# Four-layer residual trunk with gated convolution, forget-gated attention and short-convolution mixers

A Trainium2 kernel in Tile, and a series of changes to it. Each change is traced through the code, then its result is given.

The kernel carries `xs`, eight [128, 512] residual tiles, through layers A, B, C and A; each layer projects in, mixes, and projects back through `out_projection`. In the projections and the attention products the operands are split into an `F32R` high and low part, and three matmul passes per product accumulate in PSUM. `Plan` records every operation with the buffers that it reads and writes, and `trace` then simulates the engines and emits the operations sorted by start time. Large intermediates share 68 slots of tag `big`, of which the plan counts 67, while weight stages and PSUM tags are rings in which a new tile depends on the users of the tile whose place it takes. The framework adds the semaphores from the real accesses in the emitted order.

## The inputs

The reference program's inputs, by name, type and shape:

~~~text
x: float32 [1, 512, 1024]
a_norm: float32 [2, 1024]
a_w_in: float32 [2, 1024, 6144]
a_conv_w: float32 [2, 31, 2048]
a_conv_b: float32 [2, 2048]
a_ln_g: float32 [2, 2048]
a_ln_b: float32 [2, 2048]
a_w_out: float32 [2, 2048, 1024]
b_norm: float32 [1, 1024]
b_w_in: float32 [1, 1024, 8208]
b_f_bias: float32 [1, 16]
b_q_norm: float32 [1, 128]
b_k_norm: float32 [1, 128]
b_w_out: float32 [1, 2048, 1024]
c_norm: float32 [1, 1024]
c_w_in: float32 [1, 1024, 8192]
c_conv_w: float32 [1, 3, 2048]
c_w_out: float32 [1, 2048, 1024]
~~~

## The kernel

This version passes the check below.

~~~python
import heapq
from contextlib import ExitStack
import numpy as np
import concourse.bass as bass
import concourse.tile as tile
from concourse import mybir
from concourse._compat import with_exitstack
from concourse.masks import make_identity
F32 = mybir.dt.float32
F32R = mybir.dt.float32r
AF = mybir.ActivationFunctionType
A = mybir.AluOpType
P = 128
T = 512
D = 1024
ND = D // P
E = 2048
NE = E // P
HD = 128
KC = 31
EPS = 1e-6
NEG = -1e30
LAYERS = ("A", "B", "C", "A")
LAG = 9
POOL_TAPS = (0, 7, 7, 7, 7, 7, 7, 7, 7, 7, 7, 7, 7, 7, 9, 7)
PE_TILES = {0: (7, 12, 15), 3: (7, 12, 15)}
NP = 4
NL = (KC - 1 + NP - 1) // NP + 1
_VEC = {}
_n = 0
for _name, _w in (
    ("norm0", ND), ("norm1", ND), ("norm2", ND), ("norm3", ND),
    ("conv_w0", NE * KC), ("conv_w3", NE * KC),
    ("conv_b0", NE), ("conv_b3", NE),
    ("ln_g0", NE), ("ln_g3", NE), ("ln_b0", NE), ("ln_b3", NE),
    ("c_conv", NE * 3), ("q_norm", 1), ("k_norm", 1), ("f_bias", 1),
):
    _VEC[_name] = (_n, _w)
    _n += _w
NV = _n
def a_order():
    order = []
    for i in range(NE + LAG):
        if i < NE:
            order += [("val", i), ("gate", i)]
        if i >= LAG:
            order.append(("z", i - LAG))
    return order
def in_order(kind):
    if kind == "A":
        at = {"val": 0, "gate": NE, "z": 2 * NE}
        return [at[n] + i for n, i in a_order()]
    if kind == "B":
        return ["f"] + [n * NE + h for h in range(NE) for n in range(4)]
    return [n * NE + i for i in range(NE) for n in (0, 2, 1, 3)]
N_CHUNKS = sum(len(in_order(k)) + 16 for k in LAYERS)
LN_EXP = "natural_log_exp_and_others"
TABLES = {AF.Ln: LN_EXP, AF.Exp: LN_EXP, AF.Sigmoid: "sigmoid_and_others",
          AF.Silu: "silu_and_others"}
class Buf:
    def __init__(self, ring, make, slot):
        self.ring, self.make, self.slot = ring, make, slot
        self.writer, self.readers, self.used = None, [], []
        self.tile, self.left = None, 0
    def __call__(self):
        if self.tile is None:
            self.tile = self.make()
        return self.tile
class Op:
    __slots__ = ("engines", "fn", "prio", "table", "deps", "after", "unmet", "ready", "start",
                 "bufs", "new", "urgent")
class Plan:
    LATENCY = 0.15
    SLACK = 0.9
    SWITCH = 1.3
    WINDOW = 80
    LOOK, SPARE, SOON = 500, 4, 0.3
    def __init__(self, n_slots):
        self.ops, self.rings, self.n_slots = [], {}, n_slots
    def buf(self, make, ring=None, n=1, slot=False):
        b = Buf(None, make, slot)
        if ring is not None:
            tiles = self.rings.setdefault(ring, [])
            if len(tiles) >= n:
                b.ring = tiles[-n]
            tiles.append(b)
        return b
    def op(self, engines, fn, r=(), w=(), boost=0, table=None):
        o = Op()
        o.engines, o.fn, o.prio, o.table = engines, fn, len(self.ops) + boost, table
        o.urgent = boost <= -2000 and "dma" not in engines
        o.deps, o.after, o.bufs, o.new = set(), [], [], []
        me = len(self.ops)
        for b in r:
            assert b.writer is not None
            o.deps.add(b.writer)
            b.readers.append(me)
        for b in w:
            if b.writer is None:
                o.new.append(b)
                if b.ring is not None:
                    o.deps.update(b.ring.used)
            else:
                o.deps.add(b.writer)
            o.deps.update(b.readers)
            b.writer, b.readers = me, []
        for b in {id(b): b for b in (*r, *w)}.values():
            b.used.append(me)
            b.left += 1
            o.bufs.append(b)
        o.deps.discard(me)
        self.ops.append(o)
        return me
    def trace(self, switch):
        ops = self.ops
        for n, o in enumerate(ops):
            o.unmet, o.ready = len(o.deps), 0.0
            for d in o.deps:
                ops[d].after.append(n)
        free = {}
        waiting, able = {}, {}
        for o in ops:
            for e in o.engines:
                free.setdefault(e, 0.0)
                waiting.setdefault(e, [])
                able.setdefault(e, [])
        def admit(n):
            for e in ops[n].engines:
                heapq.heappush(waiting[e], (ops[n].ready, n))
        done = [False] * len(ops)
        for n, o in enumerate(ops):
            if not o.unmet:
                admit(n)
        slots = [0.0] * self.n_slots
        table = None
        order = []
        first = 0
        for _ in range(len(ops)):
            best = None
            while done[first]:
                first += 1
            for e in free:
                t = free[e]
                w, a = waiting[e], able[e]
                a[:] = [x for x in a if not done[x[1]]]
                while w and done[w[0][1]]:
                    heapq.heappop(w)
                pick = None
                while True:
                    while w and w[0][0] <= t:
                        n = heapq.heappop(w)[1]
                        if not done[n]:
                            a.append((ops[n].prio, n))
                    a.sort()
                    soon = [(ops[n].prio, n) for ready, n in w[:4]
                            if ready <= t + self.SOON and not done[n] and ops[n].urgent]
                    for prio, n in sorted(a + soon):
                        o = ops[n]
                        need = sum(b.slot for b in o.new)
                        spare = self.SPARE if n > first else 0
                        if n > first + self.LOOK or need + spare > len(slots):
                            continue
                        start = max(t, o.ready)
                        if need:
                            start = max(start, sorted(slots)[need - 1])
                        late = start + (self.SWITCH if e == "act" and o.table
                                        and o.table != table else 0.0)
                        if pick is None or (late < pick[0] - 0.05
                                            and prio < pick[2] + self.WINDOW):
                            pick = (late, start, prio if pick is None else pick[2], n)
                        if pick[0] <= t or o.urgent:
                            break
                    if pick or not w:
                        break
                    t = max(t, w[0][0])
                if pick and (best is None or pick[1] < best[0]):
                    best = (pick[1], e, pick[3])
            start, e, n = best
            o = ops[n]
            if e == "act" and o.table and o.table != table:
                table = o.table
                start += self.SWITCH
            end = start + o.engines[e]
            o.start = start
            free[e] = end
            done[n] = True
            order.append((n, e))
            for b in o.new:
                if b.slot:
                    slots.sort()
                    slots.pop(0)
            for b in o.bufs:
                b.left -= 1
                if b.slot and not b.left:
                    slots.append(end)
            for m in o.after:
                p = ops[m]
                p.unmet -= 1
                late = 0.0
                if len(p.engines) > 1 or e not in p.engines:
                    late = self.LATENCY + (self.SLACK if "pe" in p.engines else 0.0)
                p.ready = max(p.ready, end + late)
                if not p.unmet:
                    admit(m)
        order.sort(key=lambda x: (ops[x[0]].start, x[0]))
        table = None
        for n, e in order:
            o = ops[n]
            if o.table and o.table != table:
                table = o.table
                switch(table)
            o.fn(e)
@with_exitstack
def trunk(ctx: ExitStack, tc: tile.TileContext, x, w, vec, pw, out):
    nc = tc.nc
    eng = {"dve": nc.vector, "act": nc.scalar, "pool": nc.gpsimd, "pe": nc.tensor}
    N_SLOTS = 68
    AHEAD = 3
    keep = ctx.enter_context(tc.tile_pool(name="keep", bufs=1))
    big = ctx.enter_context(tc.tile_pool(name="big", bufs=1))
    stage = ctx.enter_context(tc.tile_pool(name="stage", bufs=1))
    ps = ctx.enter_context(tc.tile_pool(name="ps", bufs=1, space=bass.MemoryType.PSUM))
    scratch = ctx.enter_context(tc.tile_pool(name="scratch", bufs=1, space=bass.MemoryType.DRAM))
    plan = Plan(N_SLOTS - 1)
    PSUM_BUFS = {"mm": 3, "acc": 2, "tr": 1, "sum": 1, "o": 1}
    count = [0]
    def name_(s):
        count[0] += 1
        return f"{s}_{count[0]}"
    def slot(name, dt=F32, ring=(None, 1)):
        n = name_(name)
        return plan.buf(lambda: big.tile([P, T], dt, tag="big", name=n, bufs=N_SLOTS), *ring,
                        slot=True)
    def psum(tag, name):
        n, k = name_(name), PSUM_BUFS[tag]
        return plan.buf(lambda: ps.tile([P, T], F32, tag=tag, name=n, bufs=k), "ps_" + tag, k)
    def small(name, n, dt=F32):
        nm = name_(name)
        return plan.buf(lambda: keep.tile([P, n], dt, name=nm))
    def width(s):
        return T if s is None else s.stop - s.start
    def of(b, s):
        return b() if s is None else b()[:, s]
    def dve_time(n, fast=False):
        return 0.16 + n * (0.52e-3 if fast else 1.042e-3)
    def pe_time(n):
        return max(0.108, 0.0105 + n * 0.4225e-3)
    def act(dst, src, func, s=None, d=None, scale=None, bias=None, accum=None, table=None,
            boost=0, cost=None):
        d = s if d is None else d
        reads, kw = [src], {}
        t = 0.17 + 0.835e-3 * width(s)
        for key, val in (("scale", scale), ("bias", bias)):
            if isinstance(val, tuple):
                reads.append(val[0])
                t += 0.07
        writes = [dst] + ([accum[0]] if accum else [])
        def fn(e):
            for key, val in (("scale", scale), ("bias", bias)):
                if val is not None:
                    kw[key] = val[0]()[:, val[1]] if isinstance(val, tuple) else val
            if accum:
                kw["accum_out"] = accum[0]()[:, accum[1]]
            if func is None:
                nc.scalar.copy(of(dst, d), of(src, s))
            else:
                nc.scalar.activation(of(dst, d), of(src, s), func, **kw)
        plan.op({"act": cost or t}, fn, reads, writes, boost, table or TABLES.get(func))
    def col(c):
        return slice(c, c + 1)
    def tt(engines, dst, a, b, op, s=None, d=None, sb=None, boost=0, after=()):
        d = s if d is None else d
        sb = s if sb is None else sb
        n = width(s)
        cost = {"dve": dve_time(n), "pool": 0.14 + 2.2e-3 * n}
        def fn(e):
            eng[e].tensor_tensor(of(dst, d), of(a, s), of(b, sb), op)
        plan.op({e: cost[e] for e in engines}, fn, [a, b, *after], [dst], boost)
    def stt(dst, a, scalar, b, op0, op1, s=None, d=None, boost=0, b_f32r=False):
        d = s if d is None else d
        reads = [a, b] + ([scalar[0]] if isinstance(scalar, tuple) else [])
        def fn(e):
            c = scalar[0]()[:, scalar[1]] if isinstance(scalar, tuple) else scalar
            bb = of(b, d)
            nc.vector.scalar_tensor_tensor(of(dst, d), of(a, s), c,
                                           bb.bitcast(F32) if b_f32r else bb, op0, op1)
        t = dve_time(width(s)) + (0.06 if isinstance(scalar, tuple) else 0)
        plan.op({"dve": t}, fn, reads, [dst], boost)
    def ts(dst, a, s1, op0, s2=None, op1=None, s=None, boost=0):
        def fn(e):
            c1, c2 = (v[0]()[:, v[1]] if isinstance(v, tuple) else v for v in (s1, s2))
            if op1 is None:
                nc.vector.tensor_scalar(of(dst, s), of(a, s), c1, None, op0)
            else:
                nc.vector.tensor_scalar(of(dst, s), of(a, s), c1, c2, op0, op1)
        reads = [a] + [v[0] for v in (s1, s2) if isinstance(v, tuple)]
        plan.op({"dve": dve_time(width(s), True)}, fn, reads, [dst], boost)
    def memset(b, value, s=None, engine="pool"):
        plan.op({engine: 0.2}, lambda e: eng[e].memset(of(b, s), value), w=[b])
    def lo_part(engines, hi, src, name, s=None, d=None, boost=0, lo=None):
        d = s if d is None else d
        lo = lo or slot(name, F32R)
        n = width(s)
        cost = {"dve": dve_time(n), "pool": 0.14 + 2.2e-3 * n}
        def fn(e):
            eng[e].tensor_tensor(of(lo, d), of(src, s), of(hi, d).bitcast(F32), A.subtract)
        plan.op({e: cost[e] for e in engines}, fn, [src, hi], [lo], boost)
        return lo
    def split(src, name, engines, s=None, boost=0):
        hi = slot(f"{name}_hi", F32R)
        act(hi, src, None, s=s, boost=boost)
        return hi, lo_part(engines, hi, src, f"{name}_lo", s=s, boost=boost)
    def mms(jobs, dst, cost, reads, boost=0):
        def fn(e):
            for o, a, b, start, stop in jobs():
                nc.tensor.matmul(o, a, b, start=start, stop=stop)
        plan.op({"pe": cost}, fn, reads, dst, boost)
    vt = small("vt", NV)
    vt_late = plan.buf(vt)
    n_norm = len(LAYERS) * ND
    xs = [small(f"x{d}", T) for d in range(ND)]
    plan.op({"dma": 2.0}, lambda e: nc.sync.dma_start(vt()[:, :n_norm], vec[:, :n_norm]), w=[vt])
    def v(name, i=0, n=1):
        at, _ = _VEC[name]
        return (vt if at < n_norm else vt_late), slice(at + i, at + i + n)
    raw_ring, parts, state = {}, {}, {"load": 0, "split": 0, "at": 0}
    lo_engines = {"now": ("pool",)}
    def load_chunk():
        n = state["load"]
        b = plan.buf(lambda: stage.tile([P, 1024], F32, tag="w_raw", name=f"w_raw{n}",
                                        bufs=AHEAD), "w_raw", AHEAD)
        plan.op({"dma": 1.5}, lambda e: nc.sync.dma_start(b(), w[n]), w=[b], boost=-4000 if n >= AHEAD else 0)
        raw_ring[n] = b
        state["load"] += 1
    def split_chunk():
        n = state["split"]
        raw = raw_ring.pop(n)
        hi, lo = (plan.buf(lambda t=t: stage.tile([P, 1024], F32R, tag=t, name=f"{t}{n}",
                                                  bufs=AHEAD + 1), t, AHEAD + 1)
                  for t in ("w_hi", "w_lo"))
        act(hi, raw, None, cost=1.03, boost=-600)
        cost = {"dve": 1.7, "pool": 2.4}
        def fn(e):
            eng[e].tensor_tensor(lo(), raw(), hi().bitcast(F32), A.subtract)
        plan.op({e: cost[e] for e in lo_engines["now"]}, fn, [raw, hi], [lo], boost=-300)
        parts[n] = hi, lo
        state["split"] += 1
    def chunk():
        while state["split"] < min(N_CHUNKS, state["at"] + AHEAD + 1):
            while state["load"] < min(N_CHUNKS, state["split"] + AHEAD):
                load_chunk()
            split_chunk()
        while state["load"] < min(N_CHUNKS, state["split"] + AHEAD):
            load_chunk()
        state["at"] += 1
        return parts.pop(state["at"] - 1)
    plan.op({"act": 0.1}, lambda e: None, table=LN_EXP)
    load_chunk()
    for d in range(ND):
        plan.op({"dma": 0.8}, lambda e, d=d: nc.sync.dma_start(xs[d](), x[d]), w=[xs[d]])
    while state["load"] < AHEAD:
        load_chunk()
    plan.op({"dma": 2.0}, lambda e: nc.sync.dma_start(vt()[:, n_norm:], vec[:, n_norm:]),
            w=[vt_late])
    ones_d, ones_e, ones_h = small("ones_d", P), small("ones_e", P), small("ones_h", P)
    ones_hr = small("ones_hr", P, F32R)
    eps_t, one = small("eps_t", 1), small("one", 1)
    ident, mask = small("ident", P), small("mask", T)
    gq = small("gq", 1)
    rt, rt2 = small("rt", T // P), small("rt2", T // P)
    memset(ones_d, 1.0 / D)
    memset(ones_e, 1.0 / E)
    memset(ones_h, 1.0 / HD)
    memset(eps_t, EPS)
    memset(one, 1.0)
    memset(mask, 0.0)
    plan.op({"pool": 0.3}, lambda e: make_identity(nc, ident()), w=[ident])
    plan.op({"pool": 0.9}, lambda e: nc.gpsimd.affine_select(
        mask(), mask(), pattern=[[0, T // P], [-1, P]], compare_op=A.is_ge, fill=NEG, base=0,
        channel_multiplier=1), w=[mask])
    act(ones_hr, ones_h, None, cost=0.3)
    def sums(dst, weight, srcs, boost=0):
        for n, b in enumerate(srcs):
            mms(lambda n=n, b=b: [(dst(), weight(), b(), n == 0, n == len(srcs) - 1)], [dst],
                0.86 if weight is not ones_hr else pe_time(T), [weight, b], boost)
    def rsqrt(ms, name, boost=0, out=None, r=None):
        r, t = r or slot(name), slot("nt")
        act(r, ms, AF.Ln, bias=(eps_t, slice(0, 1)), boost=boost)
        act(r, r, AF.Exp, scale=-0.5, boost=boost)
        stt(t, ms, EPS, r, A.add, A.mult, boost=boost)
        stt(t, t, -0.5, r, A.mult, A.mult, boost=boost)
        out = out or r
        stt(out, t, 1.5, r, A.add, A.mult, boost=boost)
        return out
    def project(dst, h, fine=False, boost=0):
        hi, lo = chunk()
        hh, hl = h
        for g, (a, b) in enumerate(((hi, hh), (hi, hl), (lo, hh))):
            for ks in ([k] for k in range(ND)) if fine else [range(ND)]:
                ks = list(ks)
                mms(lambda a=a, b=b, g=g, ks=ks: [
                        (dst(), a()[:, k * P : (k + 1) * P], b[k](),
                         g == 0 and k == 0, g == 2 and k == ND - 1) for k in ks],
                    [dst], pe_time(T) * len(ks), [a, *(b[k] for k in ks)], boost)
    class Stream:
        def __init__(self, layer):
            self.layer = layer
            self.hh, self.hl = {}, {}
            self.squares = []
        def add(self, d):
            g = v(f"norm{self.layer}", d)
            a, b = slot(f"hh{self.layer}_{d}", F32R), slot(f"hl{self.layer}_{d}", F32R)
            act(a, xs[d], AF.Copy, scale=g)
            stt(b, xs[d], g, a, A.mult, A.subtract, b_f32r=True)
            self.hh[d], self.hl[d] = a, b
            sq = slot("sq")
            act(sq, xs[d], AF.Square, boost=40 if self.layer == 0 else 0)
            if self.layer == 0 or d in (0, ND - 1):
                self.squares.append(sq)
            else:
                tt(("pool", "dve"), self.squares[0], self.squares[0], sq, A.add)
        def norm(self, boost=0, out=None):
            ms = psum("sum", "ms")
            sums(ms, ones_d, self.squares, boost)
            r = self.rstd = self.rstd_ps = rsqrt(ms, f"rstd{self.layer}", boost,
                                                 out and psum(out, "rstdp"))
            if out:
                self.rstd = slot("rstd")
                act(self.rstd, r, None, boost=boost)
        def normalise(self, tags):
            hh, hl = {}, {}
            for d in range(ND):
                f = psum(tags[d % len(tags)], "hn")
                stt(f, xs[d], v(f"norm{self.layer}", d), self.rstd_ps, A.mult, A.mult,
                    boost=-2000)
                hh[d], hl[d] = split(f, f"hn{self.layer}_{d}", ("dve",), boost=-2000)
            return hh, hl
    def out_projection(layer, gh, gl, make_g, banks):
        last_layer = layer == len(LAYERS) - 1
        nxt = None if last_layer else Stream(layer + 1)
        half, pairs = ND // 2, NE // 2
        def evac(d, acc):
            tt(("dve",), xs[d], acc, xs[d], A.add)
            if last_layer:
                plan.op({"dma": 0.9}, lambda e, d=d: nc.sync.dma_start(out[d], xs[d]()), [xs[d]])
            else:
                nxt.add(d)
        accs = [psum(banks[d], f"o{d}") for d in range(half)]
        for j in range(pairs):
            hi, lo = chunk()
            for kk in range(2):
                make_g(2 * j + kk)
            for g, (a, b) in enumerate(((hi, gh), (hi, gl), (lo, gh))):
                for kk in range(2):
                    k = 2 * j + kk
                    mms(lambda a=a, b=b, g=g, kk=kk, k=k: [
                            (accs[d](), a()[:, kk * 512 + d * P : kk * 512 + (d + 1) * P], b[k](),
                             k == 0 and g == 0, k == NE - 1 and g == 2) for d in range(half)],
                        accs, pe_time(T) * half, [a, b[k]])
        for d in range(half):
            evac(d, accs[d])
        for d in range(half, ND):
            acc = psum(banks[d], f"o{d}")
            for hf in range(2):
                hi, lo = chunk()
                for g, (a, b) in enumerate(((hi, gh), (hi, gl), (lo, gh))):
                    mms(lambda a=a, b=b, g=g, hf=hf, acc=acc: [
                            (acc(), a()[:, k * P : (k + 1) * P], b[8 * hf + k](),
                             hf == 0 and k == 0 and g == 0, hf == 1 and k == 7 and g == 2)
                            for k in range(8)],
                        [acc], pe_time(T) * 8, [a, *(b[8 * hf + k] for k in range(8))])
            evac(d, acc)
        return nxt
    def conformer(layer, st):
        lo_engines["now"] = ("pool",)
        on_pe = PE_TILES[layer]
        FIRST, EARLY = 2, 7
        raw_tiles, SPREAD, SHIFTED, DIRECT = 2, 12, 4, 2
        def cw(i, s):
            return v(f"conv_w{layer}", i * KC + KC - 1 - s)
        s1, s2, m0 = slot("s1"), slot("s2"), slot("m0")
        us, d2, sz, last = {}, {}, {}, []
        tags = ["acc", "o", "acc", "tr"]
        def pool_part(i, n_pool):
            u, pacc = us[i], slot("pacc")
            shift = i >= SHIFTED
            if shift:
                plan.op({"pool": 0.15}, lambda e: nc.gpsimd.tensor_copy(
                    pacc()[:, :1], m0()[:, :1]), [m0], [pacc])
            else:
                memset(pacc, 0.0, slice(0, 1))
                act(pacc, u, AF.Copy, s=slice(0, T - 1), d=slice(1, T), scale=cw(i, 1))
            for s in range(1 if shift else 2, n_pool + 1):
                p = slot("prod")
                act(p, u, AF.Copy, s=slice(0, T - s), scale=cw(i, s))
                tt(("pool",), pacc, p, m0 if s == 1 else pacc, A.add, s=slice(0, T - s),
                   d=slice(s, T), sb=slice(s, T))
            return pacc
        def conv(i):
            n_pool = POOL_TAPS[i]
            pacc = pool_part(i, n_pool) if n_pool else None
            acc, bias = psum(tags[i % 4], f"cv{layer}_{i}"), v(f"conv_b{layer}", i)
            act(acc, us[i], AF.Copy, scale=cw(i, 0))
            for s in range(n_pool + 1, KC):
                stt(acc, us[i], cw(i, s), acc, A.mult, A.add, s=slice(0, T - s), d=slice(s, T))
            d2[i] = slot(f"d{i}")
            if pacc is None:
                act(d2[i], acc, AF.Identity, bias=bias)
            else:
                stt(d2[i], acc, bias, pacc, A.add, A.add)
        def conv_pe(i):
            n, m, C = on_pe.index(i), T // NP, P // NP
            first = -2000 if i == NE - 1 else 0
            u, acc = us[i], psum(tags[i % 4], f"cv{layer}_{i}")
            d2[i] = slot(f"d{i}")
            ua, r, oa, ob = (slot(nm) for nm in ("ua", "phases", "oa", "ob"))
            ud, od = (plan.buf(lambda nm=nm: scratch.tile([P, T], F32, name=nm))
                      for nm in (f"ud{layer}_{i}", f"od{layer}_{i}"))
            def swap(src, dram, dst):
                plan.op({"dma": 2.5}, lambda e: nc.sync.dma_start(dram(), src()), [src], [dram], first)
                for k in range(NP):
                    plan.op({"dma": 0.5 if k < NP - 1 else 1.5}, lambda e, k=k: nc.sync.dma_start(
                        dst()[k * C : (k + 1) * C, :].rearrange("c (a m) -> c a m", a=NP),
                        dram()[:, k * m : (k + 1) * m].rearrange("(a c) m -> c a m", a=NP)),
                        [dram], [dst], first)
            plan.op({"act": 0.65}, lambda e: nc.scalar.copy(
                ua()[:, :].rearrange("p (h m) -> p h m", h=NP),
                u()[:, :].rearrange("p (m h) -> p h m", h=NP)), [u], [ua], first)
            swap(ua, ud, r)
            jobs = [(g, lag) for g in range(NP) for lag in range(NL)]
            for k in range(0, len(jobs), 4):
                mats = slot("pw", ring=("pw", 5))
                plan.op({"dma": 0.8}, lambda e, mats=mats, k=k: nc.sync.dma_start(
                    mats(), pw[n if layer == 0 else len(PE_TILES[0]) + n, k // 4]), w=[mats])
                mms(lambda mats=mats, k=k: [
                        (acc()[:, g * m + lag : (g + 1) * m], mats()[:, q * P : (q + 1) * P],
                         r()[:, g * m : (g + 1) * m - lag], lag == 0, lag == NL - 1)
                        for q, (g, lag) in enumerate(jobs[k : k + 4])],
                    [acc], 0.87, [mats, r], boost=first or SPREAD * (k // 4))
            act(oa, acc, None, boost=first)
            swap(oa, od, ob)
            vb, at = v(f"conv_b{layer}", i)
            plan.op({"act": 0.7}, lambda e: nc.scalar.activation(
                d2[i]()[:, :].rearrange("p (m h) -> p h m", h=NP),
                ob()[:, :].rearrange("p (h m) -> p h m", h=NP), AF.Identity,
                bias=vb()[:, at]), [ob, vb], [d2[i]], first)
        def count_in(i):
            if i == 0:
                mp = psum("sum", "m0p")
                sums(mp, ones_d, [d2[0]])
                act(m0, mp, AF.Copy, scale=-float(D) / P)
            boost = -2000 if i == NE - 1 else 0
            if i < SHIFTED or i in on_pe:
                tt(("pool",), d2[i], d2[i], m0, A.add, boost=boost)
            if i == 0:
                plan.op({"pool": 0.8}, lambda e: nc.gpsimd.tensor_copy(s1(), d2[0]()),
                        [d2[0]], [s1])
                act(s2, d2[0], AF.Square)
                return
            sq = slot("sq")
            act(sq, d2[i], AF.Square, boost=boost)
            if i < NE - DIRECT:
                tt(("pool",), s1, s1, d2[i], A.add)
                tt(("pool",), s2, s2, sq, A.add)
            else:
                last.append(sq)
        vals, h = {}, (st.hh, st.hl)
        order = a_order()
        for n, (name, i) in enumerate(order):
            raw = n < 2 * raw_tiles
            if n == 1:
                st.norm(-2600, "sum")
                normal = st.normalise(tags)
            if n == 2 * raw_tiles:
                h = normal
            acc = psum("mm", f"{name}{layer}_{i}")
            project(acc, h, fine=n == 0)
            if raw and n == 0:
                vals[i] = acc
                continue
            if raw:
                if name == "gate" and i == 0:
                    f = slot("raw")
                    tt(("dve",), f, vals[i], st.rstd, A.mult, boost=-2500)
                    vals[i] = f
                f = slot("raw")
                tt(("dve",), f, acc, st.rstd, A.mult, boost=-2500)
                acc = f
            if name == "val":
                vals[i] = acc
            elif name == "gate":
                sg, us[i] = slot("sg"), slot("u")
                act(sg, acc, AF.Sigmoid, boost=-300)
                tt(("dve",), us[i], vals.pop(i), sg, A.mult, boost=-2500)
                (conv_pe if i in on_pe else conv)(i)
                count_in(i)
            else:
                sz[i] = slot(f"sz{i}")
                act(sz[i], acc, AF.Silu)
        mp, ep = psum("o", "meanp"), psum("sum", "e2p")
        for n, (a, b) in enumerate(zip([s1] + [d2[i] for i in range(NE - DIRECT, NE)],
                                       [s2] + last)):
            for dst, src in ((mp, a), (ep, b)):
                mms(lambda n=n, dst=dst, src=src: [
                    (dst(), ones_e(), src(), n == 0, n == DIRECT)], [dst], 0.86, [ones_e, src],
                    boost=-2000)
        mean, var = slot("mean"), slot("var")
        act(var, mp, AF.Square, boost=-2000)
        tt(("dve",), var, ep, var, A.subtract, boost=-2000)
        plan.op({"dve": 0.6}, lambda e: nc.vector.tensor_copy(mean(), mp()), [mp], [mean], -1500)
        for k in range(EARLY):
            if k < FIRST:
                tt(("dve",), d2[k], d2[k], mp, A.subtract)
            else:
                tt(("pool",), d2[k], d2[k], mean, A.subtract)
        rstd = rsqrt(var, "lnr", boost=-2000, r=psum("acc", "lnrp"))
        gh, gl = {}, {}
        lo_engines["now"] = ("pool", "dve")
        def make_g(k):
            f, first = d2[k], k < FIRST
            boost = -2500 + 10 * k if first else 0
            if k >= EARLY:
                tt(("dve",), f, f, mp, A.subtract, after=[rstd])
            tt(("dve",), f, f, rstd, A.mult, boost=boost)
            act(f, f, AF.Silu, scale=v(f"ln_g{layer}", k), bias=v(f"ln_b{layer}", k), boost=boost)
            tt(("dve",) if first else ("pool",), f, f, sz[k], A.mult, boost=boost)
            gh[k], gl[k] = split(f, f"g{layer}_{k}", ("dve",), boost=boost)
        return out_projection(layer, gh, gl, make_g, ("sum", "tr", "acc", "mm", "o", "mm", "mm", "acc"))
    def attention(layer, st):
        lo_engines["now"] = ("pool", "dve")
        NB = T // P
        qn, qs = v("q_norm")
        plan.op({"dve": 0.1}, lambda e: nc.vector.tensor_scalar(
            gq(), vt()[:, qs], float(HD) ** -0.5, None, A.mult), [qn], [gq])
        h_ = (st.hh, st.hl)
        cd = plan.buf(lambda: scratch.tile([NE, T], F32, name="cd"))
        gs, gh, gl = {}, {}, {}
        def blk(j):
            return slice(j * P, (j + 1) * P)
        def forget(fp):
            ones_row, y, e, l, lp, c, nc_ = (slot(n) for n in
                                             ("ones_row", "y", "e", "l", "lp", "c", "nc"))
            fb = v("f_bias")
            memset(ones_row, 1.0)
            tt(("dve",), y, fp, st.rstd, A.mult)
            act(e, y, AF.Abs, bias=fb)
            act(e, e, AF.Exp, scale=-1.0)
            act(l, e, AF.Ln, bias=(one, slice(0, 1)), table="natural_log")
            ts(lp, e, 1.0, A.add, 1.0, A.subtract)
            tt(("dve",), e, e, lp, A.subtract)
            tt(("dve",), l, l, e, A.add)
            ts(y, y, fb, A.add, 0.0, A.min)
            tt(("dve",), y, y, l, A.subtract)
            plan.op({"dve": 1.2}, lambda _: nc.vector.tensor_tensor_scan(
                c(), ones_row(), y(), 0.0, A.mult, A.add), [ones_row, y], [c])
            ts(nc_, c, -1.0, A.mult)
            plan.op({"dma": 2.5}, lambda _: nc.sync.dma_start(cd(), nc_()[:NE, :]), [nc_], [cd])
        def take(h, name):
            acc, f = psum("mm", f"{name}{h}"), slot(f"{name}{h}")
            project(acc, h_)
            tt(("dve",), f, acc, st.rstd, A.mult, boost=-200)
            return f
        def normalise(f, h, name, g):
            sq = slot("sq")
            act(sq, f, AF.Square)
            sp = split(sq, "sq", ("dve", "pool"))
            ms = psum("sum", f"{name}s{h}")
            sums(ms, ones_hr, sp)
            stt(f, f, g, rsqrt(ms, "r"), A.mult, A.mult)
            return split(f, f"{name}{h}", ("dve", "pool"))
        def columns():
            rp = psum("tr", "rp")
            plan.op({"pe": 0.44}, lambda _: [
                nc.tensor.transpose(rp()[:, blk(j)], st.rstd()[:, blk(j)], ident())
                for j in range(NB)], [st.rstd, ident], [rp])
            for j in range(NB):
                plan.op({"dve": 0.2}, lambda _, j=j: nc.vector.tensor_copy(
                    rt()[:, col(j)], rp()[:, j * P : j * P + 1]), [rp], [rt])
            plan.op({"dve": 0.15}, lambda _: nc.vector.tensor_tensor(
                rt2(), rt(), rt(), A.mult), [rt], [rt2])
        def queries(h):
            acc, sq = psum("mm", f"q{h}"), slot("sq")
            project(acc, h_)
            g = (gq, slice(0, 1))
            act(sq, acc, AF.Square, boost=-200)
            qh, ql = slot(f"q{h}_hi", F32R), slot(f"q{h}_lo", F32R)
            act(qh, acc, AF.Copy, scale=g, boost=-200)
            stt(ql, acc, g, qh, A.mult, A.subtract, boost=-200, b_f32r=True)
            ms = psum("sum", f"qs{h}")
            mms(lambda: [(ms()[:, col(j)], sq()[:, blk(j)], ones_h()[:, :1], True, True)
                         for j in range(NB)], [ms], 0.6, [sq, ones_h])
            m, r, t = fq[h % 2]
            def tiny(op, *bufs, w):
                plan.op({"dve": 0.17}, lambda _: op(), bufs, [w])
            tiny(lambda: nc.vector.tensor_tensor(m(), ms()[:, :NB], rt2(), A.mult), ms, rt2, w=m)
            plan.op({"act": 0.25}, lambda _: nc.scalar.activation(r(), m(), AF.Ln, bias=eps_t()),
                    [m, eps_t], [r], table=LN_EXP)
            plan.op({"act": 0.25}, lambda _: nc.scalar.activation(r(), r(), AF.Exp, scale=-0.5),
                    [r], [r], table=LN_EXP)
            tiny(lambda: nc.vector.scalar_tensor_tensor(t(), m(), EPS, r(), A.add, A.mult), m, r, w=t)
            tiny(lambda: nc.vector.scalar_tensor_tensor(t(), t(), -0.5, r(), A.mult, A.mult), r, w=t)
            tiny(lambda: nc.vector.scalar_tensor_tensor(r(), t(), 1.5, r(), A.add, A.mult), t, w=r)
            tiny(lambda: nc.vector.tensor_tensor(r(), r(), rt(), A.mult), rt, w=r)
            return qh, ql, r
        def head(h):
            neg_c = slot(f"nc{h}")
            plan.op({"dma": 2.5}, lambda e: nc.sync.dma_start(
                neg_c(), cd()[h : h + 1, :].to_broadcast([P, T])), [cd], [neg_c], boost=-300)
            masked_c = slot(f"ncm{h}")
            tt(("pool",), masked_c, neg_c, mask, A.add, boost=-200)
            qh, ql, qr = queries(h)
            kh, kl = normalise(take(h, "k"), h, "k", v("k_norm"))
            vs = take(h, "v")
            vp = psum("tr", f"vt{h}")
            plan.op({"pe": 0.44}, lambda e: [
                nc.tensor.transpose(vp()[:, blk(j)], vs()[:, blk(j)], ident())
                for j in range(NB)], [vs, ident], [vp])
            vh, vl = split(vp, f"v{h}", ("dve",))
            z = take(h, "z")
            act(z, z, AF.Silu)
            nmax, rsum = stat[h % 2]
            p = {}
            for i in reversed(range(NB)):
                s, n = slice(0, (i + 1) * P), (i + 1) * P
                lp = psum("acc", f"lg{h}_{i}")
                mms(lambda i=i, lp=lp, s=s: [
                        (lp()[:, s], a()[:, blk(i)], b()[:, s], g == 0, g == 2)
                        for g, (a, b) in enumerate(((qh, kh), (qh, kl), (ql, kh)))],
                    [lp], 3 * 0.42e-3 * n + 0.05, [qh, ql, kh, kl])
                p[i] = slot(f"p{h}_{i}")
                if i:
                    stt(p[i], lp, (qr, col(i)), neg_c, A.mult, A.add, s=slice(0, i * P))
                stt(p[i], lp, (qr, col(i)), masked_c, A.mult, A.add, s=blk(i))
                plan.op({"dve": dve_time(n)}, lambda e, i=i, s=s: nc.vector.tensor_reduce(
                    nmax[i](), p[i]()[:, s], mybir.AxisListType.X, A.max, negate=True),
                    [p[i]], [nmax[i]])
                act(p[i], p[i], AF.Exp, s=s, bias=(nmax[i], slice(0, 1)),
                    accum=(rsum[i], slice(0, 1)))
                plan.op({"dve": 0.1}, lambda e, i=i: nc.vector.reciprocal(rsum[i](), rsum[i]()),
                        [rsum[i]], [rsum[i]])
                ts(p[i], p[i], (rsum[i], slice(0, 1)), A.mult, s=s)
            pt = {}
            for j in reversed(range(NB)):
                s = slice(0, (NB - j) * P)
                tp = psum("tr" if j % 2 else "acc", f"pt{h}_{j}")
                plan.op({"pe": 0.11 * (NB - j)}, lambda e, j=j, tp=tp: [
                    nc.tensor.transpose(tp()[:, blk(i - j)], p[i]()[:, blk(j)], ident())
                    for i in range(j, NB)], [*(p[i] for i in range(j, NB)), ident], [tp])
                pt[j] = split(tp, f"pt{h}_{j}", ("dve",), s=s)
            op = psum("o", f"op{h}")
            mms(lambda: [(op()[:, j * P :], a()[:, blk(j)], pt[j][b]()[:, : (NB - j) * P],
                          g == 0 and j == 0, g == 2 and j == NB - 1)
                         for g, (a, b) in enumerate(((vh, 0), (vh, 1), (vl, 0)))
                         for j in range(NB)],
                [op], 1.75, [vh, vl, *(b for j in range(NB) for b in pt[j])])
            gs[h] = z
            tt(("dve",), z, op, z, A.mult)
        stat = [([small(f"nmax{i}{j}", 1) for j in range(NB)],
                 [small(f"rsum{i}{j}", 1) for j in range(NB)]) for i in range(2)]
        fq = [tuple(small(f"{n}{i}", NB) for n in ("qm", "qr", "qt")) for i in range(2)]
        fp = psum("mm", "f")
        project(fp, h_, fine=True)
        st.norm()
        forget(fp)
        columns()
        for h in range(NE):
            head(h)
        def make_g(k):
            gh[k], gl[k] = split(gs[k], f"g{layer}_{k}", ("dve", "pool"))
        return out_projection(layer, gh, gl, make_g, ("mm", "mm", "mm", "sum", "o", "acc", "acc", "mm"))
    def short_conv(layer, st):
        lo_engines["now"] = ("pool", "dve")
        h = (st.hh, st.hl)
        gh, gl = {}, {}
        for i in range(NE):
            up = psum("mm", f"u{i}")
            project(up, h, fine=i == 0)
            if i == 0:
                st.norm()
                rstd2 = slot("rstd2")
                tt(("dve",), rstd2, st.rstd, st.rstd, A.mult)
            u, cu, y, z = slot("u"), slot("cu"), slot("y"), slot("z")
            tt(("dve",), u, up, rstd2, A.mult)
            cp = psum("mm", f"c{i}")
            project(cp, h)
            tt(("dve",), cu, cp, u, A.mult)
            acc = psum("acc", f"sc{i}")
            ts(acc, cu, v("c_conv", i * 3 + 2), A.mult)
            for s in (1, 2):
                stt(acc, cu, v("c_conv", i * 3 + 2 - s), acc, A.mult, A.add, s=slice(0, T - s),
                    d=slice(s, T))
            tt(("dve",), y, acc, st.rstd, A.mult)
            bp = psum("mm", f"b{i}")
            project(bp, h)
            tt(("dve",), y, bp, y, A.mult)
            zp = psum("mm", f"z{i}")
            project(zp, h)
            tt(("dve",), z, zp, st.rstd, A.mult)
            act(z, z, AF.Silu)
            tt(("pool",), y, y, z, A.mult)
            gh[i], gl[i] = split(y, f"g{layer}_{i}", ("dve",))
        return out_projection(layer, gh, gl, lambda k: None,
                              ("mm", "mm", "mm", "sum", "o", "acc", "acc", "mm"))
    st = Stream(0)
    for d in range(ND):
        st.add(d)
    mixers = {"A": conformer, "B": attention, "C": short_conv}
    for layer, kind in enumerate(LAYERS):
        st = mixers[kind](layer, st)
    plan.trace(nc.scalar.preload_act_table_set)
def _chunks_in(w, kind):
    w = np.asarray(w)
    out = []
    for n in in_order(kind):
        if n == "f":
            t = np.zeros((D, P), w.dtype)
            t[:, :NE] = w[:, 4 * E :]
        else:
            t = w[:, n * P : (n + 1) * P]
        out.append(t.reshape(ND, P, P).transpose(1, 0, 2).reshape(P, 1024))
    return out
def _chunks_out(w):
    w = np.asarray(w).reshape(NE, P, D)
    out = []
    for j in range(NE // 2):
        out.append(w[2 * j : 2 * j + 2, :, :512].transpose(1, 0, 2).reshape(P, 1024))
    for d in range(ND // 2, ND):
        for hf in range(2):
            out.append(w[8 * hf : 8 * hf + 8, :, d * P : (d + 1) * P]
                       .transpose(1, 0, 2).reshape(P, 1024))
    return out
def _phases(w):
    w = np.asarray(w)
    C = P // NP
    m = np.zeros((NP, NL, NP, C, NP, C), w.dtype)
    c = np.arange(C)
    for g in range(NP):
        for l in range(NL):
            for pi in range(NP):
                for po in range(NP):
                    s = NP * l + po - pi
                    if 0 <= s < KC:
                        m[g, l, pi, c, po, c] = w[KC - 1 - s, g * C : (g + 1) * C]
    return m.reshape(NP * NL // 4, 4, P, P).transpose(0, 2, 1, 3).reshape(-1, P, 4 * P)
def _columns(a):
    a = np.asarray(a)
    n = a.shape[0] // P
    return a.reshape(n, P, -1).transpose(1, 0, 2).reshape(P, -1)
def kernel(**inputs):
    import concourse.bacc as bacc
    from concourse.bass_utils import run_bass_kernel_spmd
    g = {n: np.asarray(a) for n, a in inputs.items()}
    chunks = []
    norms = []
    count = {"A": 0, "B": 0, "C": 0}
    for kind in LAYERS:
        j = count[kind]
        count[kind] += 1
        n = kind.lower()
        chunks += _chunks_in(g[f"{n}_w_in"][j], kind) + _chunks_out(g[f"{n}_w_out"][j])
        norms.append(g[f"{n}_norm"][j])
    f_bias = np.zeros((P,), g["b_f_bias"].dtype)
    f_bias[:NE] = g["b_f_bias"][0]
    vec = {f"norm{i}": _columns(a) for i, a in enumerate(norms)}
    for j, layer in enumerate((0, 3)):
        vec[f"conv_w{layer}"] = _columns(g["a_conv_w"][j].T)
        vec[f"conv_b{layer}"] = _columns(g["a_conv_b"][j])
        vec[f"ln_g{layer}"] = _columns(g["a_ln_g"][j])
        vec[f"ln_b{layer}"] = _columns(g["a_ln_b"][j])
    vec["c_conv"] = _columns(g["c_conv_w"][0].T)
    vec["q_norm"] = g["b_q_norm"][0][:, None]
    vec["k_norm"] = g["b_k_norm"][0][:, None]
    vec["f_bias"] = f_bias[:, None]
    arrays = {
        "x": np.ascontiguousarray(g["x"][0].T.reshape(ND, P, T)),
        "w": np.ascontiguousarray(np.stack(chunks)),
        "vec": np.ascontiguousarray(np.concatenate([vec[n] for n in _VEC], axis=1)),
        "pw": np.stack([_phases(g["a_conv_w"][j][:, i * P : (i + 1) * P])
                        for j, layer in enumerate((0, 3)) for i in PE_TILES[layer]]),
    }
    nc = bacc.Bacc("TRN2", target_bir_lowering=False, num_devices=1)
    args = [
        nc.dram_tensor(n, a.shape, mybir.dt.from_np(a.dtype), kind="ExternalInput").ap()
        for n, a in arrays.items()
    ]
    args.append(nc.dram_tensor("out", (ND, P, T), F32, kind="ExternalOutput").ap())
    with tile.TileContext(nc) as tc:
        with tc.manual_schedule():
            trunk(tc, *args)
    r = run_bass_kernel_spmd(nc, [arrays], core_ids=[0])
    y = r.results[0]["out"]
    return np.ascontiguousarray(y.reshape(D, T).T)[None]
~~~

## The check

Each version is built for the chip and then run in the instruction-level simulator with its race detector on. The run must end, and the outputs must be finite and agree with the reference within bounds. A version can fail by a data race (a PSUM bank conflict among them), a semaphore race, a deadlock, NaN or inf, wrong values, a read of memory that it has not written, or a refusal by the build. The simulator fills memory that was never written with NaN and refuses most reads of bytes that still belong to an earlier tile. Tile gives a tile its slot at its first write; tiles of one tag take their slots in the order in which the code first writes them, while other ready work may be reordered; a deadlock over slots is found when the kernel is built.

## Change 1, to the kernel above

~~~diff
--- before.py
+++ after.py
@@ -414,7 +414,10 @@
             stt(b, xs[d], g, a, A.mult, A.subtract, b_f32r=True)
             self.hh[d], self.hl[d] = a, b
             sq = slot("sq")
-            act(sq, xs[d], AF.Square, boost=40 if self.layer == 0 else 0)
+            if self.layer == 0 and d % 2:
+                tt(("pool",), sq, xs[d], xs[d], A.mult)
+            else:
+                act(sq, xs[d], AF.Square, boost=40 if self.layer == 0 else 0)
             if self.layer == 0 or d in (0, ND - 1):
                 self.squares.append(sq)
             else:
@@ -440,11 +443,16 @@
         nxt = None if last_layer else Stream(layer + 1)
         half, pairs = ND // 2, NE // 2
         def evac(d, acc):
-            tt(("dve",), xs[d], acc, xs[d], A.add)
-            if last_layer:
-                plan.op({"dma": 0.9}, lambda e, d=d: nc.sync.dma_start(out[d], xs[d]()), [xs[d]])
-            else:
+            if not last_layer:
+                tt(("dve",), xs[d], acc, xs[d], A.add)
                 nxt.add(d)
+                return
+            y = [plan.buf(lambda: xs[d]()) for _ in range(2)]
+            for b, s in zip(y, (slice(0, T // 2), slice(T // 2, T))):
+                plan.op({"dve": dve_time(T // 2)}, lambda e, s=s: nc.vector.tensor_tensor(
+                    xs[d]()[:, s], acc()[:, s], xs[d]()[:, s], A.add), [acc, xs[d]], [b])
+                plan.op({"dma": 0.5}, lambda e, s=s: nc.sync.dma_start(
+                    out[d][:, s], xs[d]()[:, s]), [b])
         accs = [psum(banks[d], f"o{d}") for d in range(half)]
         for j in range(pairs):
             hi, lo = chunk()
~~~

This computes layer 0's odd-numbered squares on the pool engine and splits the last layer's residual add and output store into two halves tracked by new plan buffers `y`. Two things are to be checked: whether every earlier reader of `xs[d]` is traced before the adds that overwrite it while declaring only `y`, and whether each store follows the add of its own half.

Each half add reads `[acc, xs[d]]` and writes `[b]`, so its plan edges lead to the last matmul on `acc` and to the writer of `xs[d]`, layer 2's `evac`, which declared that write and so follows all older readers. The readers since then are `Stream.add` and `normalise` of layer 3. `hh` and `hl` feed the raw tiles' matmuls, the squares feed `rstd`, and the normalised splits feed the later `project` calls. All of these reach `mp` or `sz`, then `gh` and `gl`, then every `acc`. Each reader is thus an ancestor of the add. `trace` starts an op after its `deps` end and sorts by start, so readers are emitted first, and the framework makes the real write wait for them.

The slices are columns 0–255 and 256–511, bound by `s=s`; `d` and `acc` are parameters of `evac`. Each store reads `[b]`, whose writer is the add of that slice, and the other add touches disjoint columns. The pool squares use SBUF only and still enter `squares`.

Verdict: it passes the check.

Result: the version passed the check.

## Change 2, to the kernel above

~~~diff
--- before.py
+++ after.py
@@ -329,7 +329,7 @@
         n = state["load"]
         b = plan.buf(lambda: stage.tile([P, 1024], F32, tag="w_raw", name=f"w_raw{n}",
                                         bufs=AHEAD), "w_raw", AHEAD)
-        plan.op({"dma": 1.5}, lambda e: nc.sync.dma_start(b(), w[n]), w=[b], boost=-4000 if n >= AHEAD else 0)
+        plan.op({"dma": 1.5}, lambda e: nc.sync.dma_start(b(), w[n]), w=[b], boost=-4000 if n >= 2 * AHEAD else 0)
         raw_ring[n] = b
         state["load"] += 1
     def split_chunk():
@@ -415,7 +415,7 @@
             self.hh[d], self.hl[d] = a, b
             sq = slot("sq")
             act(sq, xs[d], AF.Square, boost=40 if self.layer == 0 else 0)
-            if self.layer == 0 or d in (0, ND - 1):
+            if d == 0 or self.layer == 0 and d >= ND // 2:
                 self.squares.append(sq)
             else:
                 tt(("pool", "dve"), self.squares[0], self.squares[0], sq, A.add)
@@ -475,9 +475,10 @@
         lo_engines["now"] = ("pool",)
         on_pe = PE_TILES[layer]
         FIRST, EARLY = 2, 7
-        raw_tiles, SPREAD, SHIFTED, DIRECT = 2, 12, 4, 2
+        raw_tiles, SPREAD, SHIFTED = 2, 12, 4
         def cw(i, s):
             return v(f"conv_w{layer}", i * KC + KC - 1 - s)
+        late = max(i for i in range(NE) if i not in on_pe)
         s1, s2, m0 = slot("s1"), slot("s2"), slot("m0")
         us, d2, sz, last = {}, {}, {}, []
         tags = ["acc", "o", "acc", "tr"]
@@ -559,7 +560,7 @@
                 return
             sq = slot("sq")
             act(sq, d2[i], AF.Square, boost=boost)
-            if i < NE - DIRECT:
+            if i != late:
                 tt(("pool",), s1, s1, d2[i], A.add)
                 tt(("pool",), s2, s2, sq, A.add)
             else:
@@ -598,11 +599,10 @@
                 sz[i] = slot(f"sz{i}")
                 act(sz[i], acc, AF.Silu)
         mp, ep = psum("o", "meanp"), psum("sum", "e2p")
-        for n, (a, b) in enumerate(zip([s1] + [d2[i] for i in range(NE - DIRECT, NE)],
-                                       [s2] + last)):
+        for n, (a, b) in enumerate(zip([s1, d2[late]], [s2] + last)):
             for dst, src in ((mp, a), (ep, b)):
                 mms(lambda n=n, dst=dst, src=src: [
-                    (dst(), ones_e(), src(), n == 0, n == DIRECT)], [dst], 0.86, [ones_e, src],
+                    (dst(), ones_e(), src(), n == 0, n == 1)], [dst], 0.86, [ones_e, src],
                     boost=-2000)
         mean, var = slot("mean"), slot("var")
         act(var, mp, AF.Square, boost=-2000)
~~~

This moves the weight-load boost threshold, folds more squares into `squares[0]`, and leaves only tile `late` out of the running sums `s1` and `s2`. Two things are to be checked: whether `s1` and `s2` include the last tile before the `mp` and `ep` matmuls read them, and whether `sums` accumulates every square once with correct start and stop flags for each layer's `squares`.

`PE_TILES` gives `on_pe` (7, 12, 15), so `late` is 14. `count_in` copies tile 0 into `s1`, adds tiles 1 to 13 and 15, and puts the square of tile 14 into `last`; `s2` follows the same indices. Each add declares `s1` or `s2` as written, so the adds form a chain whose end is tile 15. The `mp` and `ep` ops are recorded after the whole `order` loop and read `s1` and `s2`, so they depend on that end. The pairs `(s1, s2)` and `(d2[14], last[0])` carry start at 0 and stop at 1: 15 + 1 tiles. `mp` is in tag `o` and `ep` in tag `sum`, separate banks, so one start does not touch the other's group.

For layer 0, `squares` holds `d` 0, 4, 5, 6 and 7, with 1, 2 and 3 added into `squares[0]`; `sums` starts at `n == 0` and stops at 4. The other layers fold all eight squares into one tile, whose single matmul has both flags. The read of `squares[0]` depends on its newest add. The moved threshold changes priorities only.

Verdict: it passes the check.

Result: the version passed the check.

## Change 3, on top of change 1

~~~diff
--- before.py
+++ after.py
@@ -21,6 +21,7 @@
 EPS = 1e-6
 NEG = -1e30
 LAYERS = ("A", "B", "C", "A")
+WARM = 11
 LAG = 9
 POOL_TAPS = (0, 7, 7, 7, 7, 7, 7, 7, 7, 7, 7, 7, 7, 7, 9, 7)
 PE_TILES = {0: (7, 12, 15), 3: (7, 12, 15)}
@@ -68,7 +69,7 @@
         return self.tile
 class Op:
     __slots__ = ("engines", "fn", "prio", "table", "deps", "after", "unmet", "ready", "start",
-                 "bufs", "new", "urgent")
+                 "bufs", "new", "urgent", "lag")
 class Plan:
     LATENCY = 0.15
     SLACK = 0.9
@@ -85,8 +86,9 @@
                 b.ring = tiles[-n]
             tiles.append(b)
         return b
-    def op(self, engines, fn, r=(), w=(), boost=0, table=None):
+    def op(self, engines, fn, r=(), w=(), boost=0, table=None, lag=0.0):
         o = Op()
+        o.lag = lag
         o.engines, o.fn, o.prio, o.table = engines, fn, len(self.ops) + boost, table
         o.urgent = boost <= -2000 and "dma" not in engines
         o.deps, o.after, o.bufs, o.new = set(), [], [], []
@@ -369,6 +371,9 @@
     gq = small("gq", 1)
     rt, rt2 = small("rt", T // P), small("rt2", T // P)
     memset(ones_d, 1.0 / D)
+    warm = psum("o", "warm")
+    mms(lambda: [(warm()[:, :P], ones_d(), ones_d(), True, True)] * WARM, [warm], 0.4 * WARM,
+        [ones_d], -3000)
     memset(ones_e, 1.0 / E)
     memset(ones_h, 1.0 / HD)
     memset(eps_t, EPS)
@@ -483,9 +488,10 @@
         lo_engines["now"] = ("pool",)
         on_pe = PE_TILES[layer]
         FIRST, EARLY = 2, 7
-        raw_tiles, SPREAD, SHIFTED, DIRECT = 2, 12, 4, 2
+        raw_tiles, SPREAD, SHIFTED = 2, 12, 4
         def cw(i, s):
             return v(f"conv_w{layer}", i * KC + KC - 1 - s)
+        late = max(i for i in range(NE) if i not in on_pe)
         s1, s2, m0 = slot("s1"), slot("s2"), slot("m0")
         us, d2, sz, last = {}, {}, {}, []
         tags = ["acc", "o", "acc", "tr"]
@@ -524,29 +530,34 @@
             ua, r, oa, ob = (slot(nm) for nm in ("ua", "phases", "oa", "ob"))
             ud, od = (plan.buf(lambda nm=nm: scratch.tile([P, T], F32, name=nm))
                       for nm in (f"ud{layer}_{i}", f"od{layer}_{i}"))
-            def swap(src, dram, dst):
-                plan.op({"dma": 2.5}, lambda e: nc.sync.dma_start(dram(), src()), [src], [dram], first)
+            def swap(dram, dst):
                 for k in range(NP):
                     plan.op({"dma": 0.5 if k < NP - 1 else 1.5}, lambda e, k=k: nc.sync.dma_start(
                         dst()[k * C : (k + 1) * C, :].rearrange("c (a m) -> c a m", a=NP),
                         dram()[:, k * m : (k + 1) * m].rearrange("(a c) m -> c a m", a=NP)),
-                        [dram], [dst], first)
-            plan.op({"act": 0.65}, lambda e: nc.scalar.copy(
-                ua()[:, :].rearrange("p (h m) -> p h m", h=NP),
-                u()[:, :].rearrange("p (m h) -> p h m", h=NP)), [u], [ua], first)
-            swap(ua, ud, r)
+                        [dram], [dst], first, lag=2.5)
+            def phases_out(e):
+                nc.scalar.copy(ua()[:, :].rearrange("p (h m) -> p h m", h=NP),
+                               u()[:, :].rearrange("p (m h) -> p h m", h=NP))
+                nc.scalar.dma_start(ud(), ua())
+            plan.op({"act": 1.05}, phases_out, [u], [ua, ud], first, lag=3.0)
+            swap(ud, r)
             jobs = [(g, lag) for g in range(NP) for lag in range(NL)]
             for k in range(0, len(jobs), 4):
                 mats = slot("pw", ring=("pw", 5))
                 plan.op({"dma": 0.8}, lambda e, mats=mats, k=k: nc.sync.dma_start(
-                    mats(), pw[n if layer == 0 else len(PE_TILES[0]) + n, k // 4]), w=[mats])
+                    mats(), pw[n if layer == 0 else len(PE_TILES[0]) + n, k // 4]), w=[mats],
+                    lag=4.0)
                 mms(lambda mats=mats, k=k: [
                         (acc()[:, g * m + lag : (g + 1) * m], mats()[:, q * P : (q + 1) * P],
                          r()[:, g * m : (g + 1) * m - lag], lag == 0, lag == NL - 1)
                         for q, (g, lag) in enumerate(jobs[k : k + 4])],
                     [acc], 0.87, [mats, r], boost=first or SPREAD * (k // 4))
-            act(oa, acc, None, boost=first)
-            swap(oa, od, ob)
+            def conv_out(e):
+                nc.scalar.copy(oa(), acc())
+                nc.scalar.dma_start(od(), oa())
+            plan.op({"act": 1.05}, conv_out, [acc], [oa, od], first, lag=3.0)
+            swap(od, ob)
             vb, at = v(f"conv_b{layer}", i)
             plan.op({"act": 0.7}, lambda e: nc.scalar.activation(
                 d2[i]()[:, :].rearrange("p (m h) -> p h m", h=NP),
@@ -567,7 +578,7 @@
                 return
             sq = slot("sq")
             act(sq, d2[i], AF.Square, boost=boost)
-            if i < NE - DIRECT:
+            if i != late:
                 tt(("pool",), s1, s1, d2[i], A.add)
                 tt(("pool",), s2, s2, sq, A.add)
             else:
@@ -606,11 +617,10 @@
                 sz[i] = slot(f"sz{i}")
                 act(sz[i], acc, AF.Silu)
         mp, ep = psum("o", "meanp"), psum("sum", "e2p")
-        for n, (a, b) in enumerate(zip([s1] + [d2[i] for i in range(NE - DIRECT, NE)],
-                                       [s2] + last)):
+        for n, (a, b) in enumerate(zip([s1, d2[late]], [s2] + last)):
             for dst, src in ((mp, a), (ep, b)):
                 mms(lambda n=n, dst=dst, src=src: [
-                    (dst(), ones_e(), src(), n == 0, n == DIRECT)], [dst], 0.86, [ones_e, src],
+                    (dst(), ones_e(), src(), n == 0, n == 1)], [dst], 0.86, [ones_e, src],
                     boost=-2000)
         mean, var = slot("mean"), slot("var")
         act(var, mp, AF.Square, boost=-2000)
~~~

This adds warm-up matmuls, leaves only tile `late` out of `s1` and `s2`, records a `lag` per operation, and joins each phase copy with its scratch store on the scalar queue. Two things are to be checked: whether `ua` and `oa` keep their slots until those stores have read them, and whether the bank of `warm` passes to the next `o` tile in order.

`ua` appears in the plan only in `phases_out`, so `trace` counts its slot as free when that op ends, although `nc.scalar.dma_start(ud(), ua())` can still be reading. That count only shapes the emitted order. The framework releases a tile after all its accessors, the store included, so the next first write into the slot waits for the store's completion. The store's only data dependency is the copy emitted just before it, so no circle forms. `conv_out` does the same with `oa` and `od`. The `swap` reads list `[dram]`, whose writer is the joined op, and wait on the store's bytes.

`warm` is the first tile of tag `o`, which has one buffer; 11 matmuls write columns 0–127 after the `ones_d` memset. The next `o` tile is `hn` for `d` 1, as `tags[1]` is `"o"`. Its `ring` is `warm`, so `o.deps.update(b.ring.used)` places its `stt` after the matmuls, and it overwrites all 512 columns. `late` is 14: 15 tiles in `s1`, plus `d2[14]`. No line of `trace` reads `lag`.

Verdict: it passes the check.

Result: the version passed the check.

## Change 4, on top of change 3

~~~diff
--- before.py
+++ after.py
@@ -200,7 +200,7 @@
                 p.unmet -= 1
                 late = 0.0
                 if len(p.engines) > 1 or e not in p.engines:
-                    late = self.LATENCY + (self.SLACK if "pe" in p.engines else 0.0)
+                    late = self.LATENCY + o.lag + (self.SLACK if "pe" in p.engines else 0.0)
                 p.ready = max(p.ready, end + late)
                 if not p.unmet:
                     admit(m)
@@ -340,7 +340,10 @@
         hi, lo = (plan.buf(lambda t=t: stage.tile([P, 1024], F32R, tag=t, name=f"{t}{n}",
                                                   bufs=AHEAD + 1), t, AHEAD + 1)
                   for t in ("w_hi", "w_lo"))
-        act(hi, raw, None, cost=1.03, boost=-600)
+        if n == 0:
+            plan.op({"dve": 0.7}, lambda e: nc.vector.tensor_copy(hi(), raw()), [raw], [hi], -600)
+        else:
+            act(hi, raw, None, cost=1.03, boost=-600)
         cost = {"dve": 1.7, "pool": 2.4}
         def fn(e):
             eng[e].tensor_tensor(lo(), raw(), hi().bitcast(F32), A.subtract)
~~~

This adds each producer's `lag` to the ready time of consumers on other engines in `trace`, and makes chunk 0's `hi` with a vector copy instead of a scalar one. Two things are to be checked: whether the vector `tensor_copy` into `hi` gives a valid `F32R` value for the matmuls and `lo`, and whether the lagged schedule still orders slot reuse without deadlock.

For chunk 0, `nc.vector.tensor_copy(hi(), raw())` writes a tile declared `F32R`, with `[raw]` read and `[hi]` written. The vector engine already writes `F32R` matmul operands in this kernel: `stt(b, xs[d], g, a, ...)` produces `hl`. The `lo` op reads `[raw, hi]`, so it depends on the copy and subtracts the bits actually stored, `hi().bitcast(F32)`. The two parts therefore still represent `raw`, and the matmuls read `hi` with the copy as its writer.

`o.lag` is 0.0 by default and at most 4.0, and it only raises `p.ready`. A consumer still starts no earlier than its producer's `end`, so the sort by `start` keeps producers first. A new `big` tile starts no earlier than `sorted(slots)[need - 1]`, which is 0.0 for an unused place and otherwise the end of some earlier tile's last op; `lag` takes no part in that test. The emitted order thus holds at most 67 live tiles for 68 slots, and each first write finds a slot that is unused or whose users are already emitted. A store that outlives its planned end needs only data that an earlier copy wrote, so the wait for its slot ends.

Verdict: it passes the check.

Result: the version passed the check.
